# A change to a kernel

A Trainium2 kernel in Tile for eight cores. Each change is traced through the code before it is run; then its result is given, and at the end why.

## The inputs

From the reference program:

~~~python
D_MODEL = 1024
BATCH = 1
SEQ = 512
DEPTH = 1
HEAD_DIM = 64
BRANCH_WIDTH = D_MODEL // 2
N_BRANCHES = 4
Q_BLOCK = 128
FOX_HEADS = BRANCH_WIDTH // HEAD_DIM
LRU_BLOCKS = 8
LRU_BLOCK_DIM = BRANCH_WIDTH // LRU_BLOCKS
CONV_WIDTH = 4
LRU_C = 8.0
NSA_HEADS = BRANCH_WIDTH // HEAD_DIM
NSA_KV_HEADS = 2
NSA_GROUP = NSA_HEADS // NSA_KV_HEADS
NSA_KV_WIDTH = NSA_KV_HEADS * HEAD_DIM
CMP_BLOCK = 32
CMP_STRIDE = 16
CMP_HIDDEN = 2 * HEAD_DIM
SLC_BLOCK = 64
SLC_TOPK = 16
SLC_LOCAL = 2
SLC_FORCE_SCORE = 1e6
WINDOW = 512
SG_CHUNK = 128
SG_GROUPS = 8
SG_GROUP_DIM = BRANCH_WIDTH // SG_GROUPS
NORM_EPS = 1e-6
NEG_INF = -1e30
kernel_name = "hybrid_fox_rglru_nsa_sgmlp_block"
~~~

The reference program's inputs, by name, type and shape, before any split over the cores:

~~~text
x: bfloat16 [1, 512, 1024]
norm_g: bfloat16 [1, 1024]
w_in: bfloat16 [1, 1024, 10528]
b_forget: bfloat16 [1, 8]
qn_a: bfloat16 [1, 64]
kn_a: bfloat16 [1, 64]
conv_w: bfloat16 [1, 4, 512]
conv_b: bfloat16 [1, 512]
w_rg_a: bfloat16 [1, 8, 64, 64]
b_rg_a: bfloat16 [1, 512]
w_rg_x: bfloat16 [1, 8, 64, 64]
b_rg_x: bfloat16 [1, 512]
lru_lambda: bfloat16 [1, 512]
qn_c: bfloat16 [1, 64]
kn_c: bfloat16 [1, 64]
cmp_pos: bfloat16 [1, 32, 64]
cmp_k_w1: bfloat16 [1, 2048, 128]
cmp_k_w2: bfloat16 [1, 128, 64]
cmp_v_w1: bfloat16 [1, 2048, 128]
cmp_v_w2: bfloat16 [1, 128, 64]
ln_v_g: bfloat16 [1, 512]
w_spatial: bfloat16 [1, 8, 128, 128]
b_spatial: bfloat16 [1, 8, 128]
w_branch: bfloat16 [1, 4, 512, 1024]
w_out: bfloat16 [1, 1024, 1024]
~~~

## The kernel

This version passes the check below.

~~~python
from concourse import mybir, bass
G = [list(range(8))]
ALL = ("core_a", "core_b", "hbm")
BF = mybir.dt.bfloat16
F32 = mybir.dt.float32
ACT = mybir.ActivationFunctionType
OP = mybir.AluOpType
AX = mybir.AxisListType
EPS = 1e-6
NEG = -1e30
C = dict(qa=0, ka=512, va=1024, fa=1536, ga=1544, xb=2056, gb=2568, qc=3080, kcc=3592, vcc=3720,
         ksc=3848, vsc=3976, kwc=4104, vwc=4232, gate=4360, gc=4384, ud=4896, vd=5408, gd=5920, mg=6432)
def input_shard_spec():
    return {
        "b_forget": (None, ALL),
        "conv_w": (None, None, ALL),
        "conv_b": (None, ALL),
        "w_rg_a": (None, ALL, None, None),
        "b_rg_a": (None, ALL),
        "w_rg_x": (None, ALL, None, None),
        "b_rg_x": (None, ALL),
        "lru_lambda": (None, ALL),
        "ln_v_g": (None, ALL),
        "w_spatial": (None, ALL, None, None),
        "b_spatial": (None, ALL, None),
        "w_branch": (None, None, None, ALL),
    }
def kernel(tc, ins, outs):
    nc = tc.nc
    out = outs[0]
    act = nc.scalar.activation
    V, P, PE = nc.vector, nc.gpsimd, nc.tensor
    LNEXP, EXPTANH, GELU = "natural_log_exp_and_others", "exp_and_others", "gelu_and_others"
    from contextlib import ExitStack
    with ExitStack() as es:
        ET = mybir.EngineType
        es.enter_context(tc.manual_schedule(engines={ET.Activation, ET.DVE, ET.Pool, ET.PE}))
        pool = es.enter_context(tc.sbuf_pool(name="sb", bufs=1))
        rot = es.enter_context(tc.sbuf_pool(name="rot", bufs=2))
        zp = es.enter_context(tc.psum_pool(name="zp", bufs=2))
        sp = es.enter_context(tc.psum_pool(name="sp", bufs=3))
        tp = es.enter_context(tc.psum_pool(name="tp", bufs=2))
        yp = es.enter_context(tc.psum_pool(name="yp", bufs=1))
        def T(shape, dt, name):
            return pool.tile(shape, dt, name=name)
        def Z(name="z"):
            return zp.tile([128, 512], F32, name="z")
        col = lambda ap: ap.rearrange("(p o) -> p o", o=1)
        aset = nc.scalar.preload_act_table_set
        xs = T([128, 4, 1024], BF, "xs")
        xv = ins["x"][0].rearrange("(t p) d -> p t d", p=128)
        aset(LNEXP)
        gR = T([8, 128], BF, "gR")
        nc.sync.dma_start(out=gR[:], in_=ins["norm_g"][0].rearrange("(k d) -> k d", d=128))
        for t in range(4):
            nc.sync.dma_start(out=xs[:, t, :], in_=xv[:, t, :])
        pid = nc.sync.partition_id()
        grp = pid // 4
        wv = ins["w_in"][0].rearrange("(k p) c -> p k c", p=128)
        def seg(tile, off, name, idx=None):
            base = C[name]
            src = wv[:, :, base:base + 512] if idx is None else wv[:, :, base:base + 128]
            i = pid if idx is None else idx
            nc.sync.dma_start(out=tile[:, :, off:off + 64], in_=src[:, :, bass.ds(i * 64, 64)])
        q4 = pid % 4
        wE = T([128, 8, 128], BF, "wE")
        nc.sync.dma_start(out=wE[:, :, 0:64], in_=wv[:, :, C["kcc"]:C["kwc"] + 128][:, :, bass.ds((q4 + (q4 * 3) // 8) * 128 + grp * 64, 64)])
        seg(wE, 64, "xb")
        wA = T([128, 8, 128], BF, "wA"); seg(wA, 0, "qa"); seg(wA, 64, "qc")
        wK = T([128, 8, 164], BF, "wK"); seg(wK, 0, "vd"); seg(wK, 68, "va")
        nc.sync.dma_start(out=wK[:, :, 132:164], in_=wv[:, :, C["vsc"]:C["vwc"] + 128][:, :, bass.ds((q4 // 2) * 256 + (q4 % 2) * 32 + grp * 64, 32)])
        wg24 = T([128, 8, 24], BF, "wg24")
        nc.sync.dma_start(out=wg24[:], in_=wv[:, :, C["gate"]:C["gate"] + 24])
        wf8 = T([128, 8, 8], BF, "wf8")
        nc.sync.dma_start(out=wf8[:], in_=wv[:, :, C["fa"]:C["fa"] + 8])
        wB = T([128, 8, 128], BF, "wB"); seg(wB, 0, "ka"); seg(wB, 64, "ud")
        w1 = T([128, 8, 128], BF, "w1")
        for h, w in enumerate(("cmp_k_w1", "cmp_v_w1")):
            nc.sync.dma_start(out=w1[64 * h:64 * h + 64], in_=ins[w][0].rearrange("(s d) h -> d s h", d=64)[:, bass.ds(q4 * 8, 8), :])
        posT = T([128, 8], BF, "posT")
        for h in range(2):
            nc.sync.dma_start(out=posT[64 * h:64 * h + 64, :], in_=ins["cmp_pos"][0].rearrange("s d -> d s")[:, bass.ds(q4 * 8, 8)])
        w2 = T([128, 128], BF, "w2")
        nc.sync.dma_start(out=w2[:, 0:64], in_=ins["cmp_k_w2"][0])
        nc.sync.dma_start(out=w2[:, 64:128], in_=ins["cmp_v_w2"][0])
        wsp = T([128, 128], BF, "wsp")
        nc.sync.dma_start(out=wsp[:], in_=ins["w_spatial"][0, 0])
        bsp = T([1, 128], BF, "bsp")
        nc.sync.dma_start(out=bsp[:], in_=ins["b_spatial"][0, 0:1, :])
        knr = T([32, 64], BF, "knr")
        nc.sync.dma_start(out=knr[:], in_=ins["kn_c"][0:1, :].broadcast_to([32, 64]))
        lng = T([128, 64], BF, "lng")
        nc.sync.dma_start(out=lng[:], in_=ins["ln_v_g"][0:1, :].broadcast_to([128, 64]))
        wD = T([128, 8, 128], BF, "wD")
        wC = T([128, 8, 128], BF, "wC")
        def load_dc():
            V.memset(wD[0:1, 0, 0:1], 0.0)
            seg(wD, 0, "gb")
            seg(wD, 64, "gd")
            seg(wC, 0, "ga")
            seg(wC, 64, "gc")
        wM = {}
        def load_m(n, gate=True):
            t = T([128, 8, 128], BF, f"wM{n}")
            if gate:
                V.memset(t[0:1, 0, 0:1], 0.0)
            b = C["mg"] + n * 1024
            nc.sync.dma_start(out=t[:], in_=wv[:, :, b:b + 1024][:, :, bass.ds(pid * 128, 128)])
            wM[n] = t
        wb = T([128, 4, 4, 128], BF, "wb")
        def load_wb():
            V.memset(wb[0:1, 0, 0, 0:1], 0.0)
            nc.sync.dma_start(out=wb[:].rearrange("p n j c -> p n (j c)"),
                              in_=ins["w_branch"][0].rearrange("n (p j) c -> p n (j c)", j=4))
        quarter = pid % 4
        wo = T([128, 8, 256], BF, "wo")
        xsl = T([128, 256], BF, "xsl")
        wo8 = T([128, 8, 128], BF, "wo8")
        xs8 = T([128, 2, 128], BF, "xs8")
        def load_wo():
            V.memset(wo[0:1, 0, 0:1], 0.0)
            wov = ins["w_out"][0].rearrange("(k p) c -> p k c", p=128)
            nc.sync.dma_start(out=wo[:], in_=wov[:, :, bass.ds(quarter * 256, 256)])
            nc.sync.dma_start(out=xsl[:], in_=ins["x"][0][256:512, :][bass.ds((pid // 4) * 128, 128), bass.ds(quarter * 256, 256)])
            nc.sync.dma_start(out=wo8[:], in_=wov[:, :, bass.ds(pid * 128, 128)])
            nc.sync.dma_start(out=xs8[:], in_=ins["x"][0][0:256, :].rearrange("(t p) c -> p t c", p=128)[:, :, bass.ds(pid * 128, 128)])
        pidv = nc.vector.partition_id()
        q4v = pidv % 4
        zer = T([128, 512], BF, "zer")
        V.memset(zer[:], 0.0)
        ident = T([128, 128], BF, "ident")
        P.memset(ident[:], 1.0)
        P.affine_select(out=ident[:], in_=ident[:], pattern=[[-1, 128]], compare_op=OP.is_equal, fill=0.0,
                        base=0, channel_multiplier=1)
        c_eps = T([128, 1], F32, "c_eps")
        V.memset(c_eps[:], EPS)
        c_one = T([128, 1], F32, "c_one")
        V.memset(c_one[:], 1.0)
        c_tiny = T([128, 1], F32, "c_tiny")
        V.memset(c_tiny[:], 1e-35)
        ones3 = T([2, 128], BF, "ones3")
        V.memset(ones3[:], -1.0)
        c_nh = T([128, 1], F32, "c_nh")
        V.memset(c_nh[:], -0.5)
        fsel = T([64, 4], F32, "fsel")
        V.memset(fsel[:], 0.0)
        V.memset(fsel[:, 2:4], 1.0)
        flag = T([64, 4], F32, "flag")
        kvall = T([64, 8, 512], BF, "kvall")
        vall = T([128, 8, 128], BF, "vall")
        bsta = T([128, 8, 24], F32, "bsta")
        hall = T([128, 8, 62], F32, "hall")
        ybdall = T([128, 2, 4, 512], BF, "ybdall")
        yacall = [T([128, 2, 4, 256], BF, f"yacall{h}") for h in range(2)]
        mTs = {1: T([128, 8, 128], BF, "mT1")}
        yall2 = [T([128, 4, 128], BF, f"yall2{q}") for q in range(2)]
        mT2 = [T([128, 8, 128], BF, f"mT2{q}") for q in range(2)]
        fall2 = [T([128, 8, 128], BF, f"fall2{q}") for q in range(2)]
        fall = {1: T([128, 8, 256], BF, "fall1")}
        cc = es.enter_context(tc.collective(replica_groups=G, sems=15,
                                            shared_outs=[t[:] for t in (kvall, vall, bsta, hall, ybdall, *yacall, mTs[1], fall[1], *yall2, *mT2, *fall2)]))
        sems = list(cc.sems)
        def send(dst, srcs, **kw):
            sem = sems.pop(0)
            for d, s_ in srcs:
                cc.remote_dma_broadcast_einops(d, s_, remote_sem=sem, **kw)
            cc.wait_inc(sem, 16 * len(srcs), acquire=[dst])
        bones = T([128, 128], BF, "bones")
        P.memset(bones[:], 0.0)
        P.memset(bones[0:64, 0:64], 1.0 / 64)
        P.memset(bones[64:128, 64:128], 1.0 / 64)
        ld = P.dma_start
        g4 = T([128, 3], BF, "g4")
        ld(out=g4[0:64, 1:2], in_=col(ins["kn_a"][0]))
        ld(out=g4[64:128, 1:2], in_=col(ins["kn_c"][0]))
        ld(out=g4[0:64, 2:3], in_=col(ins["kn_c"][0]))
        ld(out=g4[64:128, 2:3], in_=col(ins["kn_c"][0]))
        ld(out=g4[0:64, 0:1], in_=col(ins["qn_a"][0]))
        ld(out=g4[64:128, 0:1], in_=col(ins["qn_c"][0]))
        gain = T([128, 3], F32, "gain")
        warm = zp.tile([128, 512], F32, name="z")
        for i in range(4):
            PE.matmul(warm[:], lhsT=zer[:, 0:128], rhs=zer[:], start=True, stop=True)
        for i in range(3):
            PE.matmul(warm[:], lhsT=zer[:, 0:128], rhs=zer[:], start=True, stop=True)
        gp = sp.tile([128, 8], BF, name="s")
        PE.transpose(gp[:], gR[:], ident[0:8, 0:8])
        gT = T([128, 8], BF, "gT")
        V.tensor_copy(gT[:], gp[:])
        gTf = T([128, 8], F32, "gTf")
        V.tensor_copy(gTf[:], gp[:])
        xnT = T([128, 8, 512], BF, "xnT")
        ss = T([128, 4], F32, "ss")
        rs = T([128, 4], F32, "rs")
        xn = T([128, 4, 1024], BF, "xn")
        sq = T([128, 4, 1024], BF, "sq")
        zE, zA = warm, Z()
        def ss_act(t):
            act(sq[:, t, :], xs[:, t, :], ACT.Square, accum_out=ss[:, t:t + 1])
        def ss_dve(t):
            V.scalar_tensor_tensor(out=sq[:, t, :], in0=xs[:, t, :], scalar=1.0, in1=xs[:, t, :], op0=OP.mult, op1=OP.mult,
                                   accum_out=ss[:, t:t + 1])
        def rstd(a, b):
            act(rs[:, a:b], ss[:, a:b], ACT.Ln, scale=1.0 / 1024, bias=c_eps[:])
            act(rs[:, a:b], rs[:, a:b], ACT.Exp, scale=-0.5)
        def scale(t):
            V.tensor_scalar_mul(xn[:, t, :], xs[:, t, :], rs[:, t:t + 1])
        def warmup(n, m=128):
            for _ in range(n):
                PE.matmul(dummy[:, 0:m], lhsT=zer[:, 0:128], rhs=zer[:, 0:m], start=True, stop=True)
        xps = {}
        def trans(t, pl=None):
            xp = tp.tile([128, 8, 128], BF, name="pT") if pl is None else pl.tile([128, 8, 128], BF, name="s")
            for k in range(8):
                PE.transpose(xp[:, k, :], xn[:, t, k * 128:(k + 1) * 128], ident[:])
            xps[t] = xp
        def xcopy(t, ks=range(8)):
            a, b = ks[0], ks[-1] + 1
            V.tensor_tensor(out=xnT[:, a:b, t * 128:(t + 1) * 128], in0=xps[t][:, a:b, :],
                            in1=gT[:, a:b].unsqueeze(2).to_broadcast([128, b - a, 128]), op=OP.mult)
        def half_ab(t, ps, w):
            for k in range(8):
                PE.matmul(ps[:, 128 * t:128 * t + 128], lhsT=w[:, k, :], rhs=xnT[:, k, 128 * t:128 * t + 128],
                          start=(k == 0), stop=(k == 7), skip_group_check=True)
        def baf(t):
            half_ab(t, zE, wE)
            half_ab(t, zA, wA)
        dummy = sp.tile([128, 512], F32, name="s")
        def xcopy_act(t, ks):
            for k in ks:
                act(xnT[:, k, t * 128:(t + 1) * 128], xps[t][:, k, :], ACT.Copy, scale=gTf[:, k:k + 1])
        ss_act(0)
        rstd(0, 1)
        scale(0)
        ss_dve(2)
        ss_act(1)
        rstd(1, 2)
        warmup(8)
        trans(0)
        scale(1)
        xcopy(0)
        warmup(8)
        trans(1)
        ss_act(3)
        rstd(2, 4)
        xcopy_act(1, range(8))
        scale(2)
        scale(3)
        half_ab(0, zE, wE)
        trans(2, sp)
        trans(3, sp)
        half_ab(0, zA, wA)
        xcopy(2)
        xcopy(3)
        baf(1)
        kT = T([128, 512], BF, "kT")
        qT = T([128, 512], BF, "qT")
        q2T = T([64, 512], BF, "q2T")
        sqs, nrm = {}, {}
        def qk_sq(h):
            c = slice(256 * h, 256 * h + 256)
            s2 = rot.tile([128, 512], BF, name="s2", bufs=2)
            act(s2[:, 0:256], zA[:, c], ACT.Square)
            act(s2[:, 256:512], zE[:, c], ACT.Square)
            sqs[h] = s2
        def qk_ms(h):
            pm = sp.tile([128, 512], F32, name="s")
            PE.matmul(pm[:], lhsT=bones[:], rhs=sqs[h][:], start=True, stop=True)
            rr = rot.tile([128, 512], F32, name="rr")
            act(rr[:], pm[:], ACT.Ln, bias=c_eps[:])
            act(rr[:, 0:256], rr[:, 0:256], ACT.Exp, scale=-0.5)
            act(rr[0:64, 256:512], rr[0:64, 256:512], ACT.Exp, scale=flag[0:64, 1:2])
            nrm[h] = rr
        kvm = T([64, 512], BF, "kvm")
        def qk_out(h):
            c = slice(256 * h, 256 * h + 256)
            V.scalar_tensor_tensor(out=kvm[:, c], in0=zE[0:64, c], scalar=flag[0:64, 3:4], in1=nrm[h][0:64, 256:512], op0=OP.mult, op1=OP.mult)
            V.scalar_tensor_tensor(out=qT[:, c], in0=zA[:, c], scalar=gain[:, 0:1], in1=nrm[h][:, 0:256], op0=OP.mult, op1=OP.mult)
        def q2_out(h):
            c = slice(256 * h, 256 * h + 256)
            P.tensor_copy(q2T[:, c], qT[64:128, c])
        V.tensor_copy(flag[0:64, 0:1], fsel[:, bass.ds(q4v, 1)])
        V.tensor_scalar_mul(flag[0:64, 1:2], flag[0:64, 0:1], -0.5)
        V.tensor_scalar(flag[0:64, 2:3], g4[0:64, 2:3], -1.0, flag[0:64, 0:1], OP.add, OP.mult)
        V.tensor_scalar_add(flag[0:64, 3:4], flag[0:64, 2:3], 1.0)
        qk_sq(0)
        baf(2)
        qk_ms(0)
        V.tensor_scalar_mul(gain[:, 0:1], g4[:, 0:1], 0.125)
        V.tensor_copy(gain[:, 1:3], g4[:, 1:3])
        baf(3)
        maskn = T([128, 128], BF, "maskn")
        P.memset(maskn[:], 0.0)
        P.affine_select(out=maskn[:], in_=maskn[:], pattern=[[-1, 128]], compare_op=OP.is_ge, fill=NEG,
                        base=0, channel_multiplier=1)
        tri = T([128, 512], BF, "tri")
        P.memset(tri[:], 1.0)
        P.affine_select(out=tri[:], in_=tri[:], pattern=[[1, 512]], compare_op=OP.is_ge, fill=0.0,
                        base=0, channel_multiplier=-1)
        bfg = T([128, 1], BF, "bfg")
        ld(out=bfg[:], in_=ins["b_forget"][0:1, 0:1].broadcast_to([128, 1]))
        lam = T([128, 1], BF, "lam")
        cw = T([128, 5], BF, "cw")
        ld(out=cw[64:128, 0:4], in_=ins["conv_w"][0].rearrange("j c -> c j"))
        wrg = T([128, 128], BF, "wrg")
        for u in range(2):
            r = slice(64 * u, 64 * u + 64)
            ld(out=cw[r, 4:5], in_=col(ins["conv_b"][0]))
            ld(out=lam[r, :], in_=col(ins["lru_lambda"][0]))
            ld(out=wrg[r, 0:64], in_=ins["w_rg_a"][0, 0])
            ld(out=wrg[r, 64:128], in_=ins["w_rg_x"][0, 0])
        brg = T([128, 2], BF, "brg")
        bh = T([128, 2], F32, "bh")
        for u in range(2):
            r = slice(64 * u, 64 * u + 64)
            ld(out=brg[r, 0:1], in_=col(ins["b_rg_a"][0]))
            ld(out=brg[r, 1:2], in_=col(ins["b_rg_x"][0]))
        onesr = T([1, 64], BF, "onesr")
        V.memset(onesr[:], 1.0)
        rowm = T([2, 1], F32, "rowm")
        P.memset(rowm[:], 0.0)
        P.affine_select(out=rowm[:], in_=rowm[:], pattern=[[0, 1]], compare_op=OP.not_equal, fill=-1.0,
                        base=-1, channel_multiplier=1)
        F = {}
        X = {}
        def op(name, *args):
            def reg(f):
                F[name] = lambda: f(*args)
                return f
            return reg
        xbp = T([128, 515], BF, "xbp")
        V.memset(xbp[64:128, 0:3], 0.0)
        zgs = T([128, 33 * 16], BF, "zgs")
        V.memset(zgs[:, 512:528], 0.0)
        kcT = T([128, 32], BF, "kcT")
        V.memset(kcT[:], 0.0)
        lk = T([128, 5], F32, "lk")
        cwf = T([128, 5], F32, "cwf")
        bff = T([128, 1], F32, "bff")
        cd = T([128, 4, 64], BF, "cd")
        kf = T([128, 4, 68], F32, "kf")
        vdz, fg = kf[:, :, 0:64], kf[:, :, 64:67]
        vat = T([128, 4, 64], BF, "vat")
        vh = T([128, 4, 32], BF, "vh")
        gt = T([128, 4, 3], F32, "gt")
        gv = T([128, 4, 64], F32, "gv")
        gu = T([128, 512], BF, "gu")
        bst = T([128, 4, 6], F32, "bst")
        ksw = T([128, 512], BF, "ksw")
        vsw = T([128, 4, 128], BF, "vsw")
        tb = T([128, 8, 31], BF, "tb")
        gbase = (pidv // 4) * 4
        def YAC():
            if "yac" not in X:
                X["yac"] = yp.tile([128, 512], F32, name="y")
                PE.matmul(X["yac"][:], lhsT=zer[:, 0:128], rhs=zer[:], start=True, stop=True, skip_group_check=True)
            return X["yac"]
        cm01 = T([128, 4, 32], F32, "cm01")
        cmneg = T([128, 4, 32], F32, "cmneg")
        @op("cms")
        def _():
            P.memset(cm01[:], 1.0)
            P.affine_select(out=cm01[:], in_=cm01[:], pattern=[[128, 4], [-16, 32]], compare_op=OP.is_ge, fill=0.0,
                            base=-31, channel_multiplier=1)
            P.memset(cmneg[:], 0.0)
            P.affine_select(out=cmneg[:], in_=cmneg[:], pattern=[[128, 4], [-16, 32]], compare_op=OP.is_ge, fill=NEG,
                            base=-31, channel_multiplier=1)
        op("sq1", 1)(qk_sq)
        op("ms1", 1)(qk_ms)
        for h in range(2):
            op(f"qo{h}", h)(qk_out)
            op(f"q2{h}", h)(q2_out)
        @op("rr1")
        def _():
            pass
        @op("skv")
        def _():
            send(kvall[:], [(kvall[:], kvm[:])], repeat="R p f -> S p R f")
        @op("ksw")
        def _():
            for u in range(2):
                V.tensor_copy(ksw[64 * u:64 * u + 64, :], kvall[:, bass.ds(gbase + 2 + u, 1), :].rearrange("p o f -> p (o f)"))
        @op("zgs")
        def _():
            for u in range(2):
                V.tensor_copy(zgs[64 * u:64 * u + 64, 0:512], kvall[:, bass.ds(gbase + u, 1), :].rearrange("p o f -> p (o f)"))
        @op("tb")
        def _():
            V.tensor_tensor(out=tb[:], in0=zgs[:, bass.ds(q4v * 8, 496)].rearrange("p (j s) -> p s j", s=16)[:, 0:8, :],
                            in1=posT[:].unsqueeze(2).to_broadcast([128, 8, 31]), op=OP.add)
        def hid(a):
            X[f"h{a}"] = h = (tp.tile([128, 512], F32, name="pT") if a else sp.tile([128, 512], F32, name="s"))
            for s in range(8):
                PE.matmul(h[:, 0:31], lhsT=w1[a:a + 64, s, :], rhs=tb[a:a + 64, s, :], start=(s == 0), stop=(s == 7))
        op("hkv", 0)(hid)
        op("hv", 64)(hid)
        hpart = T([128, 2, 31], F32, "hpart")
        @op("hp")
        def _():
            for a in range(2):
                V.tensor_copy(hpart[:, a, :], X[f"h{64 * a}"][:, 0:31])
        @op("sh")
        def _():
            send(hall[:], [(hall[:], hpart[:].rearrange("p a j -> p (a j)"))], repeat="R p f -> S p R f")
        sqB = T([64, 512], BF, "sqB")
        rrB = T([64, 512], F32, "rrB")
        def zB(h):
            if h == 0:
                X["zB"] = yp.tile([128, 512], F32, name="y")
            for k in range(4 * h, 4 * h + 4):
                PE.matmul(X["zB"][:], lhsT=wB[:, k, :], rhs=xnT[:, k, :], start=(k == 0), stop=(k == 7))
        op("zB0", 0)(zB)
        op("zB1", 1)(zB)
        @op("sqB")
        def _():
            act(sqB[:], X["zB"][0:64, :], ACT.Square)
        @op("msB")
        def _():
            X["pB"] = sp.tile([128, 512], F32, name="s")
            PE.matmul(X["pB"][0:64, :], lhsT=bones[0:64, 0:64], rhs=sqB[:], start=True, stop=True)
        @op("rrB")
        def _():
            act(rrB[:], X["pB"][0:64, :], ACT.Ln, bias=c_eps[0:64, :])
            act(rrB[:], rrB[:], ACT.Exp, scale=-0.5)
        @op("ko")
        def _():
            V.scalar_tensor_tensor(out=kT[0:64, :], in0=X["zB"][0:64, :], scalar=gain[0:64, 1:2], in1=rrB[:], op0=OP.mult, op1=OP.mult)
        op("GELU", GELU)(aset)
        op("LN2", LNEXP)(aset)
        @op("gu")
        def _():
            act(gu[64:128, :], X["zB"][64:128, :], ACT.Gelu)
        @op("wkg")
        def _():
            V.tensor_copy(wK[:, :, 64:67], wg24[:].rearrange("p k (s h) -> p k s h", h=8)[:, :, :, bass.ds(pidv, 1)].rearrange("p k s o -> p k (s o)"))
            V.tensor_copy(wK[:, :, 67:68], wf8[:, :, bass.ds(pidv, 1)])
            V.tensor_copy(bff[:], bfg[:])
        def ktile(h):
            X[f"K{h}"] = ps = sp.tile([128, 512], F32, name="s")
            for t in (2 * h, 2 * h + 1):
                for k in range(8):
                    PE.matmul(ps[:, 164 * (t % 2):164 * (t % 2) + 164], lhsT=xnT[:, k, t * 128:(t + 1) * 128], rhs=wK[:, k, :],
                              start=(k == 0), stop=(k == 7), skip_group_check=True)
        def kcopy(h):
            pv_ = X[f"K{h}"][:, 0:328].rearrange("p (t c) -> p t c", t=2)
            V.tensor_copy(vh[:, 2 * h:2 * h + 2, :], pv_[:, :, 132:164])
            V.tensor_copy(kf[:, 2 * h:2 * h + 2, :], pv_[:, :, 0:68])
            V.tensor_copy(vat[:, 2 * h:2 * h + 2, :], pv_[:, :, 68:132])
        for h in range(2):
            op(f"K{h}", h)(ktile)
            op(f"ky{h}", h)(kcopy)
        @op("svh")
        def _():
            send(vall[:], [(vall[:], vh[:].rearrange("p t c -> p (t c)"))], repeat="R p f -> S p R f")
        @op("vsw")
        def _():
            V.tensor_copy(vsw[:].rearrange("p t (q c) -> p q t c", q=4),
                          vall[:, bass.ds(gbase, 4), :].rearrange("p q (t c) -> p q t c", c=32))
        fls = T([128, 3, 4], F32, "fls")
        fsp = T([128, 2, 4, 2], BF, "fsp")
        chi = T([2, 512], BF, "chi")
        caug = T([2, 512], BF, "caug")
        @op("fl0")
        def _():
            V.tensor_scalar(fls[:, 0, :], kf[:, :, 67], bff[:], 0.0, OP.add, OP.min)
        @op("flA")
        def _():
            act(fls[:, 1, :], kf[:, :, 67], ACT.Abs, bias=bff[:])
            act(fls[:, 1, :], fls[:, 1, :], ACT.Exp, scale=-1.0)
            act(fls[:, 1, :], fls[:, 1, :], ACT.Ln, bias=c_one[:])
        @op("fl1")
        def _():
            ls = fls[:, 2, :]
            lsb = ls.unsqueeze(2).to_broadcast([128, 4, 2])
            V.tensor_sub(ls, fls[:, 0, :], fls[:, 1, :])
            V.tensor_copy(fsp[:, 0], lsb)
            V.tensor_tensor(out=fsp[:, 1], in0=lsb, in1=fsp[:, 0], op=OP.subtract)
        @op("fcp")
        def _():
            X["fc"] = fc = sp.tile([128, 512], F32, name="s")
            for t in range(4):
                for h in range(2):
                    PE.matmul(fc[0:2, 128 * t:512], lhsT=fsp[:, h, t, :], rhs=tri[:, 0:512 - 128 * t], start=(t == 0 and h == 0), stop=True,
                              skip_group_check=True)
        @op("chi")
        def _():
            V.tensor_copy(chi[:], X["fc"][0:2, :])
        @op("caug")
        def _():
            V.scalar_tensor_tensor(out=caug[:], in0=chi[:], scalar=rowm[:], in1=X["fc"][0:2, :], op0=OP.mult, op1=OP.add)
        @op("gt")
        def _():
            act(gt[:], fg, ACT.Tanh, scale=0.5)
        @op("gts")
        def _():
            V.tensor_scalar(gt[:], gt[:], 1.0, 0.5, OP.add, OP.mult)
        @op("gv")
        def _():
            act(gv[:], vdz, ACT.Gelu)
        @op("bst")
        def _():
            for t in range(4):
                V.bn_stats(out=bst[:, t, :], in_=gv[:, t, :])
        @op("sbs")
        def _():
            send(bsta[:], [(bsta[:], bst[:].rearrange("p t s -> p (t s)"))], repeat="R p f -> S p R f")
        xc = T([128, 256], BF, "xc")
        rt = T([128, 512], F32, "rt")
        thr = rt[:, 0:256]
        tl = T([128, 256], F32, "tl")
        thi = T([128, 256], F32, "thi")
        a2 = T([128, 256], F32, "a2")
        la = T([128, 256], F32, "la")
        hc = T([128, 1], F32, "hc")
        hb = T([64, 512], F32, "hb")
        @op("lk1")
        def _():
            V.tensor_scalar_mul(lk[:, 0:1], lam[:], -1.0)
            V.tensor_tensor(out=lk[:, 1:2], in0=lk[:, 0:1], in1=lam[:], op=OP.min)
        @op("lkA")
        def _():
            act(lk[:, 1:2], lk[:, 1:2], ACT.Exp)
            act(lk[:, 1:2], lk[:, 1:2], ACT.Ln, bias=c_one[:])
        @op("lk2")
        def _():
            V.scalar_tensor_tensor(out=lk[:, 2:3], in0=lk[:, 0:1], scalar=0.0, in1=lk[:, 1:2], op0=OP.max, op1=OP.add)
            V.tensor_scalar_mul(lk[:, 3:4], lk[:, 2:3], -4.0)
            V.tensor_scalar_mul(lk[:, 4:5], lk[:, 2:3], -8.0)
        @op("cwp")
        def _():
            V.tensor_copy(cwf[64:128, :], cw[64:128, :])
            V.tensor_copy(cwf[0:64, 4:5], cw[0:64, 4:5])
            V.tensor_scalar_mul(bh[:], brg[:], 0.5)
        @op("cd")
        def _():
            for j in range(4):
                P.tensor_scalar_mul(cd[64:128, j, :], ident[64:128, 64:128], cwf[64:128, j:j + 1])
        @op("xbp")
        def _():
            V.tensor_copy(xbp[64:128, 3:515], zE[64:128, :])
        @op("cvp")
        def _():
            X["cv"] = cv = tp.tile([128, 512], F32, name="pT")
            for u in range(2):
                for j in range(4):
                    PE.matmul(cv[64 * u:64 * u + 64, 0:256], lhsT=cd[64:128, j, :], rhs=xbp[64:128, 256 * u + j:256 * u + j + 256],
                              start=(j == 0), stop=(j == 3), skip_group_check=True)
        @op("xc")
        def _():
            V.tensor_scalar_add(xc[:], X["cv"][:, 0:256], cwf[:, 4:5])
        @op("pr")
        def _():
            X["pr"] = pr = tp.tile([128, 512], F32, name="pT")
            for u in range(2):
                r = slice(64 * u, 64 * u + 64)
                for g in range(2):
                    c = slice(256 * g, 256 * g + 256)
                    PE.matmul(pr[r, c], lhsT=wrg[r, 64 * g:64 * g + 64], rhs=xc[r, :], start=True, stop=True, skip_group_check=True)
        @op("thr")
        def _():
            for g in range(2):
                c = slice(256 * g, 256 * g + 256)
                act(rt[:, c], X["pr"][:, c], ACT.Tanh, scale=0.5, bias=bh[:, g:g + 1])
        @op("tl")
        def _():
            act(tl[:], thr, ACT.Tanh, scale=lk[:, 3:4], bias=lk[:, 3:4])
        @op("thA")
        def _():
            V.scalar_tensor_tensor(out=thi[:], in0=rt[:, 256:512], scalar=1.0, in1=xc[:], op0=OP.add, op1=OP.mult)
        steps = [("s", 3), ("w", 3), ("s", 2), ("w", 2), ("a", 3), ("a", 2), ("s", 1), ("w", 1), ("s", 0), ("w", 0), ("a", 1), ("a", 0)]
        kswf = ksw[:]
        sk = dict(a=(kT[:], qT, 0, vat, 0, None), s=(kswf, q2T, 0, vsw, 0, 1), w=(kswf, qT, 64, vsw, 64, 2))
        S, ST, PB, PP, PT = {}, {}, {}, {}, {}
        def qk(x):
            kind, i = steps[x]
            kt, qt, r0, _, _, g = sk[kind]
            n = 128 * (i + 1)
            s = sp.tile([128, 512], F32, name="s")
            PE.matmul(s[:, n - 128:n], lhsT=ident[:], rhs=maskn[:], start=True, stop=False, skip_group_check=True)
            PE.matmul(s[:, 0:n], lhsT=qt[r0:r0 + 64, 128 * i:n], rhs=kt[r0:r0 + 64, 0:n], start=False, stop=True, skip_group_check=True)
            if g is None:
                PE.matmul(s[:, 0:n], lhsT=ones3[:], rhs=caug[:, 0:n], start=False, stop=True, skip_group_check=True)
            S[x] = s
        def mx(x):
            n = 128 * (steps[x][1] + 1)
            st = rot.tile([128, 4], F32, name="st", bufs=12)
            V.tensor_reduce(out=st[:, 0:1], in_=S[x][:, 0:n], axis=AX.X, op=OP.max, negate=True)
            ST[x] = st
        def ex(x):
            n = 128 * (steps[x][1] + 1)
            p = rot.tile([128, 512], BF, name="p", bufs=8)
            act(p[:, 0:n], S[x][:, 0:n], ACT.Exp, bias=ST[x][:, 0:1], accum_out=ST[x][:, 1:2])
            PB[x] = p
        def nm(x):
            kind, i = steps[x]
            g = sk[kind][5]
            n = 128 * (i + 1)
            p, st = PB[x], ST[x]
            V.reciprocal(st[:, 2:3], st[:, 1:2])
            if g is not None:
                V.tensor_scalar(p[:, 0:n], p[:, 0:n], st[:, 2:3], gt[:, i, g:g + 1], OP.mult, OP.mult)
            else:
                V.tensor_scalar_mul(p[:, 0:n], p[:, 0:n], st[:, 2:3])
        def tr(x):
            pp = tp.tile([128, 4, 128], BF, name="pT")
            for j in range(steps[x][1] + 1):
                PE.transpose(pp[:, j, :], PB[x][:, 128 * j:128 * j + 128], ident[:])
            PP[x] = pp
        def cp(x):
            n = steps[x][1] + 1
            pt = rot.tile([128, 4, 128], BF, name="pt", bufs=6)
            nc.scalar.copy(pt[:, 0:n, :], PP[x][:, 0:n, :])
            PT[x] = pt
        def pv(x):
            kind, i = steps[x]
            _, _, _, vt, v0, _ = sk[kind]
            ro = 0 if kind == "a" else 64
            for j in range(i + 1):
                PE.matmul(YAC()[ro:ro + 64, 128 * i:128 * i + 128], lhsT=vt[:, j, v0:v0 + 64], rhs=PT[x][:, j, :],
                          start=False, stop=True, skip_group_check=True)
        for x in range(12):
            for nm_, f in (("qk", qk), ("mx", mx), ("ex", ex), ("nm", nm), ("tr", tr), ("cp", cp), ("pv", pv)):
                op(f"{nm_}{x}", x)(f)
        op("lm2", 2)(load_m)
        op("lwb")(load_wb)
        op("lwo")(load_wo)
        op("ldc")(load_dc)
        op("lm1", 1)(load_m)
        op("lm3", 3)(load_m)
        op("lm0", 0)(load_m)
        op("EXPT", EXPTANH)(aset)
        tbd = T([128, 2, 512], BF, "tbd")
        tac = T([128, 2, 512], BF, "tac")
        gates = {1: tbd[:, 0, :], 3: tbd[:, 1, :], 0: tac[:, 0, :], 2: tac[:, 1, :]}
        zm = {}
        th = {c: T([128, 512], BF, "th" + c) for c in "DC"}
        sg = {c: T([128, 512], BF, "sg" + c) for c in "DC"}
        sC, sD = sg["C"], sg["D"]
        def half(key, w, h):
            if h == 0:
                zm[key] = Z()
            for k in range(4 * h, 4 * h + 4):
                PE.matmul(zm[key][:], lhsT=(wM[key] if w is None else w)[:, k, :], rhs=xnT[:, k, :], start=(k == 0), stop=(k == 7))
        def sa(c):
            act(th[c][:], zm[c][:], ACT.Tanh, scale=0.5)
        def sb(c):
            V.scalar_tensor_tensor(out=sg[c][:], in0=th[c][:], scalar=1.0, in1=zm[c][:], op0=OP.add, op1=OP.mult)
        def mt(n):
            act(gates[n], zm[n][:], ACT.Tanh, scale=0.5)
        for c, w in (("D", wD), ("C", wC)):
            op(f"z{c}0", c, w, 0)(half)
            op(f"z{c}1", c, w, 1)(half)
            op(f"s{c}a", c)(sa)
            op(f"s{c}b", c)(sb)
        for n in range(4):
            op(f"m{n}0", n, None, 0)(half)
            op(f"m{n}1", n, None, 1)(half)
            op(f"mt{n}", n)(mt)
        hx = T([128, 62], F32, "hx")
        he = T([128, 62], F32, "he")
        hs = T([128, 62], BF, "hs")
        kcz = T([32, 64], F32, "kcz")
        kss = T([32, 1], F32, "kss")
        vcs = T([32, 64], BF, "vcs")
        kc2 = T([32, 64], F32, "kc2")
        kcn = T([32, 64], BF, "kcn")
        scm = T([128, 4, 32], F32, "scm")
        cst = T([128, 2, 4], F32, "cst")
        pc = T([128, 4, 32], BF, "pc")
        pcT = T([32, 512], BF, "pcT")
        @op("hx")
        def _():
            V.tensor_reduce(out=hx[:], in_=hall[:, bass.ds((pidv // 4) * 4, 4), :].rearrange("p r f -> p f r"), axis=AX.X, op=OP.add)
        @op("he")
        def _():
            act(he[:], hx[:], ACT.Exp, scale=-1.0)
        @op("hs")
        def _():
            V.tensor_scalar_add(he[:], he[:], 1.0)
            V.reciprocal(he[:], he[:])
            V.tensor_mul(hs[:], hx[:], he[:])
        @op("kcv")
        def _():
            X["kcv"] = kcv = tp.tile([128, 512], F32, name="pT")
            for o in range(2):
                PE.matmul(kcv[0:31, 64 * o:64 * o + 64], lhsT=hs[:, 31 * o:31 * o + 31], rhs=w2[:, 64 * o:64 * o + 64], start=True, stop=True,
                          skip_group_check=True)
        @op("kc1")
        def _():
            kcv = X["kcv"]
            V.tensor_copy(kcz[0:31, :], kcv[0:31, 0:64])
            V.tensor_copy(vcs[0:31, :], kcv[0:31, 64:128])
            V.scalar_tensor_tensor(out=kc2[0:31, :], in0=kcz[0:31, :], scalar=1.0 / 64, in1=kcz[0:31, :], op0=OP.mult, op1=OP.mult,
                                   accum_out=kss[0:31, :])
            V.tensor_scalar_add(kss[0:31, :], kss[0:31, :], EPS)
        @op("kpow")
        def _():
            P.tensor_tensor(out=kss[0:31, :], in0=kss[0:31, :], in1=c_nh[0:31, :], op=OP.pow)
        @op("kcn")
        def _():
            V.scalar_tensor_tensor(out=kcn[0:31, :], in0=kcz[0:31, :], scalar=kss[0:31, :], in1=knr[0:31, :], op0=OP.mult, op1=OP.mult)
        @op("kcp")
        def _():
            X["kcp"] = kcp = tp.tile([128, 128], BF, name="pT")
            PE.transpose(kcp[0:64, 0:31], kcn[0:31, :], ident[0:31, 0:31])
        @op("kct")
        def _():
            V.tensor_copy(kcT[0:64, 0:31], X["kcp"][0:64, 0:31])
        @op("sc")
        def _():
            X["sc"] = sc = tp.tile([128, 512], F32, name="pT")
            for i in range(4):
                PE.matmul(sc[:, 32 * i:32 * i + 32], lhsT=q2T[:, 128 * i:128 * i + 128], rhs=kcT[0:64, :], start=True, stop=True,
                          skip_group_check=True)
        @op("scm")
        def _():
            V.tensor_tensor(out=scm[:], in0=X["sc"][:, 0:128].rearrange("p (i c) -> p i c", i=4), in1=cmneg[:], op=OP.add)
            V.tensor_reduce(out=cst[:, 0, :], in_=scm[:], axis=AX.X, op=OP.max)
            V.tensor_tensor(out=scm[:], in0=scm[:], in1=cst[:, 0, :].unsqueeze(2).to_broadcast([128, 4, 32]), op=OP.subtract)
        @op("sce")
        def _():
            act(scm[:], scm[:], ACT.Exp)
        @op("cst")
        def _():
            V.tensor_mul(scm[:], scm[:], cm01[:])
            V.tensor_reduce(out=cst[:, 1, :], in_=scm[:], axis=AX.X, op=OP.add)
            V.tensor_scalar_max(cst[:, 1, :], cst[:, 1, :], 1e-30)
            V.reciprocal(cst[:, 1, :], cst[:, 1, :])
            V.tensor_mul(cst[:, 1, :], cst[:, 1, :], gt[:, :, 0])
            V.tensor_tensor(out=pc[:], in0=scm[:], in1=cst[:, 1, :].unsqueeze(2).to_broadcast([128, 4, 32]), op=OP.mult)
        @op("pcp")
        def _():
            X["pcp"] = pcp = tp.tile([128, 1024], BF, name="pT")
            for i in range(4):
                PE.transpose(pcp[0:32, 128 * i:128 * i + 128], pc[:, i, :], ident[:])
        @op("pct")
        def _():
            V.tensor_copy(pcT[:], X["pcp"][0:32, 0:512])
        @op("pvc")
        def _():
            PE.matmul(YAC()[64:128, :], lhsT=vcs[0:31, :], rhs=pcT[0:31, :], start=False, stop=True, skip_group_check=True)
        yac = T([128, 512], BF, "yac")
        ybd = T([128, 512], BF, "ybd")
        @op("a2e")
        def _():
            act(a2[:], thr, ACT.Exp, scale=lk[:, 4:5], bias=lk[:, 4:5])
        @op("a2m")
        def _():
            V.scalar_tensor_tensor(out=a2[:], in0=a2[:], scalar=1.0, in1=tl[:], op0=OP.add, op1=OP.mult)
        @op("a2l")
        def _():
            act(a2[:], a2[:], ACT.Ln, scale=-1.0, bias=c_tiny[:])
        @op("a2x")
        def _():
            act(a2[:], a2[:], ACT.Exp, scale=0.5)
        @op("a2t")
        def _():
            P.tensor_mul(a2[:], a2[:], thi[:])
        @op("la")
        def _():
            act(la[:], thr, ACT.Exp, scale=lk[:, 3:4], bias=lk[:, 3:4])
        @op("hb")
        def _():
            V.tensor_tensor_scan(out=hb[:, 0:256], data0=la[0:64, :], data1=a2[0:64, :], initial=0.0, op0=OP.mult, op1=OP.add)
            V.tensor_copy(hc[64:128, :], hb[:, 255:256])
            V.tensor_tensor_scan(out=hb[:, 256:512], data0=la[64:128, :], data1=a2[64:128, :], initial=hc[64:128, 0:1], op0=OP.mult, op1=OP.add)
        @op("yb")
        def _():
            V.scalar_tensor_tensor(out=ybd[0:64, :], in0=hb[:], scalar=0.25, in1=sD[0:64, :], op0=OP.mult, op1=OP.mult)
        bst2 = T([128, 4, 48], F32, "bst2")
        mv = T([128, 4, 2], F32, "mv")
        ri = T([128, 4], F32, "ri")
        vn = T([128, 4, 64], BF, "vn")
        gd2 = T([128, 512], BF, "gd2")
        wT = T([128, 128], BF, "wT")
        @op("bst2")
        def _():
            P.tensor_copy(bst2[:].rearrange("p t (r s) -> p t r s", s=6), bsta[:].rearrange("p r (t s) -> p t r s", s=6))
        @op("mv")
        def _():
            for t in range(4):
                V.bn_aggr(out=mv[:, t, :], in_=bst2[:, t, :])
            V.tensor_scalar_add(ri[:], mv[:, :, 1], EPS)
        @op("rip")
        def _():
            P.tensor_tensor(out=ri[:], in0=ri[:], in1=c_nh[:, 0:1].to_broadcast([128, 4]), op=OP.pow)
        @op("gvs")
        def _():
            for t in range(4):
                P.tensor_scalar(gv[:, t, :], gv[:, t, :], mv[:, t, 0:1], ri[:, t:t + 1], OP.subtract, OP.mult)
        @op("vn")
        def _():
            P.tensor_tensor(out=vn[:], in0=gv[:], in1=lng[:].unsqueeze(1).to_broadcast([128, 4, 64]), op=OP.mult)
        @op("gd2")
        def _():
            P.tensor_mul(gd2[64:128, :], gu[64:128, :], sD[64:128, :])
        @op("wtp")
        def _():
            X["wtp"] = wtp = tp.tile([128, 128], BF, name="pT")
            PE.transpose(wtp[:], wsp[:], ident[:])
        @op("wtc")
        def _():
            V.tensor_tensor(out=wT[:], in0=X["wtp"][:], in1=tri[:, 0:128], op=OP.mult)
        @op("mixp")
        def _():
            X["mix"] = mix = Z()
            PE.matmul(mix[64:128, :], lhsT=onesr[:], rhs=bsp[:].unsqueeze(1).to_broadcast([1, 4, 128]), start=True, stop=True, skip_group_check=True)
            for t in range(4):
                PE.matmul(mix[64:128, 128 * t:128 * t + 128], lhsT=vn[:, t, :], rhs=wT[:], start=False, stop=True, skip_group_check=True)
        @op("yd")
        def _():
            V.scalar_tensor_tensor(out=ybd[64:128, :], in0=X["mix"][64:128, :], scalar=0.5, in1=gd2[64:128, :], op0=OP.mult, op1=OP.mult)
        REP = dict(repeat="R (a j) f -> S (R a) j f", sizes={"j": 4})
        bdsem = sems.pop(0)
        mbd, mfin = {}, {}
        @op("gb")
        def _():
            cc.remote_dma_broadcast_einops(ybdall[:, 0], ybd[0:64, :], remote_sem=bdsem, **REP)
        @op("gd")
        def _():
            cc.remote_dma_broadcast_einops(ybdall[:, 1], ybd[64:128, :], remote_sem=bdsem, **REP)
            cc.wait_inc(bdsem, 32, acquire=[ybdall[:]])
        def gate(r, c):
            V.scalar_tensor_tensor(out=yac[r, c], in0=X["yac"][r, c], scalar=0.5, in1=sC[r, c], op0=OP.mult, op1=OP.mult)
        op("g1", slice(0, 128), slice(256, 512))(gate)
        op("g0", slice(64, 128), slice(0, 256))(gate)
        op("ga1", slice(0, 64), slice(128, 256))(gate)
        op("ga0", slice(0, 64), slice(0, 128))(gate)
        @op("s1")
        def _():
            send(yacall[1][:], [(yacall[1][:, n], yac[64 * n:64 * n + 64, 256:512]) for n in range(2)], **REP)
        @op("s0")
        def _():
            send(yacall[0][:, 1], [(yacall[0][:, 1], yac[64:128, 0:256])], **REP)
        def sa_(q):
            send(yall2[q][:], [(yall2[q][:], yac[0:64, 128 * q:128 * q + 128])], **REP)
        def proj_bd(h):
            c = slice(256 * h, 256 * h + 256)
            X[f"bd{h}"] = ps = Z()
            for b, n in enumerate((1, 3)):
                for j in range(4):
                    PE.matmul(ps[:, 256 * b:256 * b + 256], lhsT=wb[:, n, j, :], rhs=ybdall[:, b, j, c], start=(j == 0), stop=(j == 3),
                              skip_group_check=True)
        def post_bd(h):
            c = slice(256 * h, 256 * h + 256)
            m = T([128, 2, 256], BF, f"mb{h}")
            V.scalar_tensor_tensor(out=m[:], in0=tbd[:, :, c], scalar=1.0, in1=X[f"bd{h}"][:].rearrange("p (b f) -> p b f", b=2), op0=OP.add, op1=OP.mult)
            o = T([128, 256], BF, f"mbd{h}")
            V.tensor_add(o[:], m[:, 0, :], m[:, 1, :])
            mbd[h] = o
        def proj(h, b):
            X[f"p{b}{h}"] = ps = Z()
            for j in range(4):
                PE.matmul(ps[:, 0:256], lhsT=wb[:, 2 * b, j, :], rhs=yacall[h][:, b, j, :], start=(j == 0), stop=(j == 3))
        def post(h, b):
            m = T([128, 256], BF, f"ma{h}{b}")
            V.scalar_tensor_tensor(out=m[:], in0=tac[:, b, 256 * h:256 * h + 256], scalar=1.0, in1=X[f"p{b}{h}"][:, 0:256], op0=OP.add, op1=OP.mult)
            if b == 1:
                o = T([128, 256], BF, f"mac{h}")
                V.tensor_add(o[:], m[:], mbd[h][:])
                mbd[h] = o
            else:
                o = T([128, 2, 4, 128], BF, f"mfin{h}")
                dup = lambda a: a[:].rearrange("p (b t) -> p b t", b=2).unsqueeze(2).to_broadcast([128, 2, 4, 128])
                V.tensor_tensor(out=o[:], in0=dup(m), in1=dup(mbd[h]), op=OP.add)
                mfin[h] = o
        for h in (0, 1):
            op(f"pbd{h}", h)(proj_bd)
            op(f"pbm{h}", h)(post_bd)
            op(f"pc{h}", h, 1)(proj)
            op(f"pcm{h}", h, 1)(post)
        op("pa1", 1, 0)(proj)
        op("pam1", 1, 0)(post)
        @op("a2a")
        def _():
            send(mTs[1][:], [(mTs[1][:], mfin[1][:].rearrange("p b q t -> p (b q) t"))], rearrange="R p S t -> S p R t")
        @op("fn1")
        def _():
            X["fn1"] = fp = Z()
            for k in range(8):
                PE.matmul(fp[:, 0:256], lhsT=mTs[1][:, k, :], rhs=wo[:, k, :], start=(k == 0), stop=(k == 7))
        fin1 = T([128, 256], BF, "fin1")
        @op("fnm1")
        def _():
            V.scalar_tensor_tensor(out=fin1[:], in0=X["fn1"][:, 0:256], scalar=0.5, in1=xsl[:], op0=OP.mult, op1=OP.add)
        @op("f1")
        def _():
            send(fall[1][:], [(fall[1][:], fin1[:])], repeat="R p f -> S p R f")
        @op("o1")
        def _():
            ov = out[0].rearrange("(h t p) c -> h p t c", p=128, t=2)
            fv = fall[1][:].rearrange("p (t q) c -> p t (q c)", q=4)
            nc.sync.dma_start(out=ov[1], in_=fv)
        mq = {q: T([128, 128], BF, f"mq{q}") for q in range(2)}
        finq = {q: T([128, 128], BF, f"finq{q}") for q in range(2)}
        def proj_q(q):
            X[f"pq{q}"] = ps = Z()
            for j in range(4):
                PE.matmul(ps[:, 0:128], lhsT=wb[:, 0, j, :], rhs=yall2[q][:, j, :], start=(j == 0), stop=(j == 3))
        def post_q(q):
            c = slice(128 * q, 128 * q + 128)
            V.scalar_tensor_tensor(out=mq[q][:], in0=tac[:, 0, c], scalar=1.0, in1=X[f"pq{q}"][:, 0:128], op0=OP.add, op1=OP.mult)
            V.tensor_add(mq[q][:], mq[q][:], mbd[0][:, c])
        def send_m(q):
            send(mT2[q][:], [(mT2[q][:], mq[q][:])], repeat="R p f -> S p R f")
        def final_q(q):
            X[f"fq{q}"] = fp = Z()
            for k in range(8):
                PE.matmul(fp[:, 0:128], lhsT=mT2[q][:, k, :], rhs=wo8[:, k, :], start=(k == 0), stop=(k == 7))
        def fin_q(q):
            V.scalar_tensor_tensor(out=finq[q][:], in0=X[f"fq{q}"][:, 0:128], scalar=0.5, in1=xs8[:, q, :], op0=OP.mult, op1=OP.add)
        def send_f(q):
            send(fall2[q][:], [(fall2[q][:], finq[q][:])], repeat="R p f -> S p R f")
        def out_q(q):
            ov = out[0][128 * q:128 * q + 128, :]
            fv = fall2[q][:].rearrange("p r c -> p (r c)")
            for t in range(2):
                (nc.sync if t else nc.scalar).dma_start(out=ov[64 * t:64 * t + 64, :], in_=fv[64 * t:64 * t + 64, :])
        for q in (0, 1):
            for nm_, f in (("sa", sa_), ("pq", proj_q), ("pqm", post_q), ("sm", send_m), ("fq", final_q), ("fqm", fin_q), ("sf", send_f), ("oq", out_q)):
                op(f"{nm_}{q}", q)(f)
        order = ("ldc wkg xbp zB0 sq1 qo0 cms ms1 zB1 rr1 cwp q20 lk1 K1 cd lkA qo1 sqB K0 lk2 "
                 "ky1 skv q21 lm0 lm1 lm3 lm2 lwb msB lwo ky0 cvp rrB svh fl0 zD0 xc flA zgs ksw "
                 "pr GELU tb wtp zD1 wtc ko thr hkv vsw qk0 fl1 qk1 gv thA hv tl zC0 bst gu "
                 "hp sbs gt mx0 sh LN2 fcp mx1 zC1 chi a2e gts la caug ex0 a2m hx ex1 qk4 bst2 "
                 "nm0 a2l qk5 mv he a2x tr0 hs rip EXPT qk3 nm1 kcv a2t mx4 cp0 gvs sDa tr1 kc1 "
                 "pv0 ex4 sDb cp1 qk2 mx5 m10 sCa nm4 gd2 ex5 mx3 tr4 nm5 ex3 qk7 kpow pv1 mx2 vn "
                 "cp4 tr5 qk11 kcn ex2 mx7 m11 nm3 cp5 nm2 ex7 pv5 mx11 mt1 kcp tr2 sCb qk8 ex11 qk6 "
                 "mx8 pv4 cp2 kct mx6 sc ex8 m30 nm7 ex6 scm tr7 pv2 nm6 sce tr3 cp7 m31 cst cp3 "
                 "pv3 mt3 mixp hb pcp m00 yd qk10 yb m20 mx10 gb gd pct ex10 nm8 pvc nm10 tr8 m01 "
                 "cp8 g1 nm11 s1 pv8 qk9 mt0 m21 mx9 ex9 nm9 tr11 tr6 mt2 pv7 pbd1 cp11 cp6 tr9 pv6 "
                 "pbm1 pc1 cp9 pv9 tr10 pv11 g0 pa1 cp10 pcm1 s0 pv10 ga0 pbd0 ga1 sa0 pam1 sa1 pbm0 pc0 "
                 "a2a pq1 pcm0 pq0 pqm1 pqm0 fn1 sm1 sm0 fnm1 f1 fq1 fq0 fqm1 sf1 fqm0 sf0 o1 oq1 oq0 ")
        for name in order.split():
            F[name]()
~~~

## The check

Each version is built for the chip and then run in the instruction-level simulator with its race detector on. The run must end, and the outputs must be finite and agree with the reference within bounds. A version can fail by a data race, a semaphore race, a deadlock, NaN or inf, wrong values, a read of memory that it has not written, or a refusal by the build. The simulator fills memory that was never written with NaN and refuses most reads of bytes that still belong to an earlier tile. Tile gives a tile its slot at its first write; tiles of one tag take their slots in the order in which the code first writes them, while other ready work may be reordered; a deadlock over slots is found when the kernel is built.

## Change 1, to the kernel above

~~~diff
--- before.py
+++ after.py
@@ -919,17 +919,28 @@
         for q in (0, 1):
             for nm_, f in (("sa", sa_), ("pq", proj_q), ("pqm", post_q), ("sm", send_m), ("fq", final_q), ("fqm", fin_q), ("sf", send_f), ("oq", out_q)):
                 op(f"{nm_}{q}", q)(f)
-        order = ("ldc wkg xbp zB0 sq1 qo0 cms ms1 zB1 rr1 cwp q20 lk1 K1 cd lkA qo1 sqB K0 lk2 "
-                 "ky1 skv q21 lm0 lm1 lm3 lm2 lwb msB lwo ky0 cvp rrB svh fl0 zD0 xc flA zgs ksw "
-                 "pr GELU tb wtp zD1 wtc ko thr hkv vsw qk0 fl1 qk1 gv thA hv tl zC0 bst gu "
-                 "hp sbs gt mx0 sh LN2 fcp mx1 zC1 chi a2e gts la caug ex0 a2m hx ex1 qk4 bst2 "
-                 "nm0 a2l qk5 mv he a2x tr0 hs rip EXPT qk3 nm1 kcv a2t mx4 cp0 gvs sDa tr1 kc1 "
-                 "pv0 ex4 sDb cp1 qk2 mx5 m10 sCa nm4 gd2 ex5 mx3 tr4 nm5 ex3 qk7 kpow pv1 mx2 vn "
-                 "cp4 tr5 qk11 kcn ex2 mx7 m11 nm3 cp5 nm2 ex7 pv5 mx11 mt1 kcp tr2 sCb qk8 ex11 qk6 "
-                 "mx8 pv4 cp2 kct mx6 sc ex8 m30 nm7 ex6 scm tr7 pv2 nm6 sce tr3 cp7 m31 cst cp3 "
-                 "pv3 mt3 mixp hb pcp m00 yd qk10 yb m20 mx10 gb gd pct ex10 nm8 pvc nm10 tr8 m01 "
-                 "cp8 g1 nm11 s1 pv8 qk9 mt0 m21 mx9 ex9 nm9 tr11 tr6 mt2 pv7 pbd1 cp11 cp6 tr9 pv6 "
-                 "pbm1 pc1 cp9 pv9 tr10 pv11 g0 pa1 cp10 pcm1 s0 pv10 ga0 pbd0 ga1 sa0 pam1 sa1 pbm0 pc0 "
-                 "a2a pq1 pcm0 pq0 pqm1 pqm0 fn1 sm1 sm0 fnm1 f1 fq1 fq0 fqm1 sf1 fqm0 sf0 o1 oq1 oq0 ")
+        order = ("ldc wkg xbp zB0 cms sq1 qo0 zB1 lk1 q20 ms1 cwp lkA K0 cd rr1 lk2 K1 ky0 sqB "
+                 "qo1 msB ky1 q21 cvp rrB skv lm3 svh fl0 lm1 zC0 xc flA ko pr GELU fl1 zC1 zgs "
+                 "ksw wtp thr fcp tb wtc qk3 gv chi hkv tl hv vsw zD0 gt gu caug LN2 gts hp "
+                 "zD1 thA sh bst lm0 mx3 sbs qk5 a2e lm2 yz lwb ex3 a2m hx a2l qk0 bst2 mx5 he "
+                 "qk4 a2x nm3 ex5 a2t mx0 tr3 EXPT qk1 mv f3 nm5 rip cp3 hs tr5 sCa pv3 f1 cp5 "
+                 "gvs sCb sDa kcv pv5 ex0 kc1 m10 la nm0 qk2 sDb kpow tr0 m11 vn mx2 cp0 kcn gd2 "
+                 "ex2 lwo hb kcp m30 mt1 m31 nm2 yb tr2 kct gb mx1 mt3 pv0 sc cp2 m00 mx4 ex1 "
+                 "scm ex4 pv2 m01 nm1 sce nm4 tr1 cst mt0 tr4 qk6 cp1 qk8 qk9 cp4 pv1 mixp mx8 mx9 "
+                 "ex8 mx6 pcp ex9 nm8 pv4 ex6 yd tr8 m20 cp8 nm6 gd nm9 pv8 qk7 pct qk11 mx7 pvc "
+                 "mx11 tr6 ex7 tr9 g1 qk10 ex11 nm7 s1 m21 cp6 nm11 cp9 mx10 pv9 tr7 ex10 pbd1 mt2 fz "
+                 "nm10 cp7 pc1 pbm1 pv7 pv6 tr11 tr10 g0 pa1 cp11 pcm1 s0 cp10 pv11 pv10 pbd0 ga0 ga1 sa0 "
+                 "pam1 sa1 f1 pbm0 a2a pc0 pq1 pcm0 f1 pq0 pqm1 pqm0 fn1 sm1 sm0 f2 fnm1 f1 fq1 fq0 "
+                 "fqm1 sf1 fqm0 sf0 o1 oq1 oq0 ")
+        def fill(n):
+            for _ in range(n):
+                PE.matmul((X["late"][0:64, :] if "late" in X else YAC()[0:64, :]), lhsT=zer[:, 0:64], rhs=zer[:], start="late" in X, stop=True,
+                          skip_group_check=True)
+        @op("fz")
+        def _():
+            X["late"] = sp.tile([128, 512], F32, name="s")
+        op("yz")(YAC)
+        for n in range(1, 13):
+            op(f"f{n}", n)(fill)
         for name in order.split():
             F[name]()
~~~

### Trace

1. The hunks, in order.
 - The `order` string is replaced: the same operations are permuted, with `yz`, `fz`, `f1`, `f2`, `f3` inserted. It touches the tags `z` (2 slots), `s` (3), `pT` (2), `y` (1), the rotating `p`, `pt`, `st`, and the sends' semaphores.
 - `fill(n)` adds n matmuls of `zer` into rows 0:64 of `X["late"]`, or of `YAC()` if that is absent.
 - `fz` makes `X["late"]` in tag `s`.
 - `yz` registers `YAC`.
 - `for n in range(1, 13): op(f"f{n}", n)(fill)` registers `f1` to `f12`.

2. Operands of the fill. `lhsT=zer[:, 0:64]` and `rhs=zer[:]` are both bf16 SBUF with K=128, M=64, N=512; the output is 64 partitions × 512 fp32, which is one bank. Before `late` exists, `start=False` adds zero to `yac`. The Trainium skill's PSUM page says a matmul without the first flag adds where the written bit is set, and `YAC` first covers all 128 rows with `start=True`. Adding zero changes no value. With `late`, `start=True` overwrites a tile nobody reads. Both are legal.

3. Does `yz` take the `y` slot while `zB` is in use? The readers of `zB` are `sqB` (`sqB ... qo1 msB`), `ko` (`flA ko pr`) and `gu` (`gt gu caug`). All stand before `yz`, which comes after `lm2`. The slot can be handed over.

4. Tag `s` (3 slots).
 - `K0`, `K1`, `msB` are read by `ky0`, `ky1`, `rrB`.
 - Then come `fcp`, `qk3`, `hkv`. `qk5` takes `fcp`'s slot after `caug`, `qk0` takes `hkv`'s after `hp`, and `qk4` takes `qk3`'s after `ex3`.
 - `qk1` follows `ex5`, `qk2` follows `ex0`, and `qk6 qk8 qk9` follow `ex2`, `ex1`, `ex4`.
 - `qk7` and `qk11` follow `ex8`, `ex9` and `ex6`; `qk10` follows `ex7`.
 - `late` is first written at the `f1` after `sa1`, beyond `ex10`. No cycle is found.

5. Tag `z` (2 slots).
 - `zC` and `zD` follow `qo1`, the last reader of `zA` and `zE`.
 - `m10` follows `sCb`; `m30` follows `sDb`; `m00` follows `mt1`; `mixp` follows `mt3`; `m20` follows `mt0`; `pbd1` follows `yd`; `pc1` follows `mt2`.
 - `pa1` follows `pbm1`; `pbd0` follows `pcm1`; `pc0` follows `pam1`; `pq1` follows `pbm0`; `pq0` follows `pcm0`.
 - `fn1` follows `pqm1`, `fq1` follows `pqm0`, and `fq0` follows `fnm1`. Every reader precedes the reuse.

6. Tag `pT` (2 slots). The run is `cvp`/`xc`, `pr`/`thr`, `wtp`/`wtc`, `hv`/`hp`, `tr3`/`cp3`, `tr5`/`cp5`, `kcv`/`kc1`, `tr0`/`cp0`, `kcp`/`kct`, `tr2`/`cp2`, `sc`/`scm`, `tr1`/`cp1`, `tr4`/`cp4`, `pcp`/`pct`, `tr8`/`cp8`, `tr6`/`cp6`, `tr9`/`cp9`, `tr7`/`cp7`. Each third allocation follows the reader of the first: `sc` comes after `kct`, and `tr4` after `scm`. The last ones, `tr11 tr10`, come after `cp9` and `cp7`.

7. Data order.
 - `caug` precedes `qk5`, the first step of kind `a`; `ksw` precedes `qk3`; `gts` precedes `nm3`.
 - `la` precedes `hb`, and `sDb` precedes `yb` and `gd2`.
 - `pv` of steps 0 to 5 and `pvc` all precede `g1`; `pv8`, `pv9`, `pv7`, `pv6` precede `g0`; `pv11` and `pv10` precede `ga0` and `ga1`.
 - `gv` and `gu` lie between `GELU` and `LN2`; `a2l` and `a2x` precede `EXPT`. The table sets fit the functions as before.

8. New names: who held `f1` before the loop? The decorator is `F[name] = lambda: f(*args)`, a plain dictionary store. Earlier, `@op("f1")` stored
 `send(fall[1][:], [(fall[1][:], fin1[:])], repeat="R p f -> S p R f")`.
 The loop at the end runs with n=1 and stores `F["f1"] = fill(1)` over it. The loop runs before `F[name]()` is called, so the later definition holds for every `f1`. The names `f2` to `f12` meet no earlier operation: `fl0`, `fl1`, `fq0`, `fcp` and `fn1` are spelled differently.

9. What the `f1` entries now do. `order` names `f1` after `pv3`, after `sa1`, after `pcm0` and after `fnm1`. The first runs a zero matmul into `yac`; the other three run zero matmuls into `late`. The one after `fnm1` was meant to broadcast `fin1`. No other operation does so: `fin1` is written by `fnm1` and read nowhere else.

10. Writers of `fall[1]`. The tile `fall1` [128, 8, 256] appears in `shared_outs`, in the lost send, and in `o1`. There is no memset of it. Every core runs this same code, so no peer writes it remotely either. Its `cc.wait_inc(sem, 16, acquire=[dst])` is lost too.

11. The reader remains: `o1` runs `nc.sync.dma_start(out=ov[1], in_=fv)` with `fv` over all of `fall[1]`, that is 128 × 8 × 256 bf16 elements, and writes output rows 256 to 511. Those bytes have no writer on any schedule. In the simulator unwritten memory holds NaN, so the read is of never-written bytes, and the output half would carry NaN if the read itself were let through.

12. Semaphores. The sends are `skv`, `svh`, `sbs`, `sh`, `bdsem`, `s1`, `s0`, `sa0`, `sa1`, `a2a`, `sm1`, `sm0`, `sf1`, `sf0`: 14 of the 15, with one unused. Pops occur in one code order on all cores, so increments and waits stay paired. No wait is left without its increment, hence no hang from this.

13. Weighing. The slots, the permuted order and the fill operands close. The name collision does not: it is certain on every schedule, and its first effect is `o1` reading `fall[1]`, which nothing has written. NaN in the output is the same fault seen one step later. The forecast is a read of unwritten memory, with NaN in the output as the alternative reading.

Verdict before the run: it reads memory that it has not written, or goes out of bounds (chance of passing: 3 in 100).

### Result

The version read memory that it had not written, or went out of bounds.

~~~text
concourse.bass_interp.WorkerFailure: Worker process crashed during simulation: 1 (exit code 1), 2 (exit code 1), 3 (exit code 1), 4 (exit code 1), 5 (exit code 1), 6 (exit code 1), 7 (exit code 1), 8 (exit code 1)
Worker 1 raised RuntimeError: Attempt to read data for sbuf tensor fall1_200 (id: 51) accessed memory that's uninitialized
(The other workers' errors are in this exception's `raised`, and on stderr.)
~~~

## Trying a fix

Steps 8 to 11 found it: `op(f"f{n}", n)(fill)` at n=1 replaces the send in `F["f1"]`, so `o1` reads unwritten `fall[1]`, the message's `fall1_200`. The fills need their own names, `fi1` to `fi12`; only the `f1` after `fnm1` stays a send.

~~~diff
--- before.py
+++ after.py
@@ -924,5 +924,5 @@
                  "ksw wtp thr fcp tb wtc qk3 gv chi hkv tl hv vsw zD0 gt gu caug LN2 gts hp "
                  "zD1 thA sh bst lm0 mx3 sbs qk5 a2e lm2 yz lwb ex3 a2m hx a2l qk0 bst2 mx5 he "
-                 "qk4 a2x nm3 ex5 a2t mx0 tr3 EXPT qk1 mv f3 nm5 rip cp3 hs tr5 sCa pv3 f1 cp5 "
+                 "qk4 a2x nm3 ex5 a2t mx0 tr3 EXPT qk1 mv fi3 nm5 rip cp3 hs tr5 sCa pv3 fi1 cp5 "
                  "gvs sCb sDa kcv pv5 ex0 kc1 m10 la nm0 qk2 sDb kpow tr0 m11 vn mx2 cp0 kcn gd2 "
                  "ex2 lwo hb kcp m30 mt1 m31 nm2 yb tr2 kct gb mx1 mt3 pv0 sc cp2 m00 mx4 ex1 "
@@ -931,5 +931,5 @@
                  "mx11 tr6 ex7 tr9 g1 qk10 ex11 nm7 s1 m21 cp6 nm11 cp9 mx10 pv9 tr7 ex10 pbd1 mt2 fz "
                  "nm10 cp7 pc1 pbm1 pv7 pv6 tr11 tr10 g0 pa1 cp11 pcm1 s0 cp10 pv11 pv10 pbd0 ga0 ga1 sa0 "
-                 "pam1 sa1 f1 pbm0 a2a pc0 pq1 pcm0 f1 pq0 pqm1 pqm0 fn1 sm1 sm0 f2 fnm1 f1 fq1 fq0 "
+                 "pam1 sa1 fi1 pbm0 a2a pc0 pq1 pcm0 fi1 pq0 pqm1 pqm0 fn1 sm1 sm0 fi2 fnm1 f1 fq1 fq0 "
                  "fqm1 sf1 fqm0 sf0 o1 oq1 oq0 ")
         def fill(n):
@@ -942,5 +942,5 @@
         op("yz")(YAC)
         for n in range(1, 13):
-            op(f"f{n}", n)(fill)
+            op(f"fi{n}", n)(fill)
         for name in order.split():
             F[name]()
~~~

`f1` again broadcasts `fin1` into `fall[1]` and announces its count before `o1`. It runs once, so the sends take 15 semaphores, exactly the number requested. The other entries remain zero matmuls, and no `fi` name was registered earlier. Slots and data order recount cleanly. The remaining risk is a fault in the permuted order, or in the fills into `yac` and `late`, that the missing send hid. Chance of passing: 88 in 100.

The patched version passed the check.

The run confirms that fills under names of their own, and one `f1` kept as the send, clear the refused read and the check; the patched version was not run on a chip. The patch cures the fault, adds no ordering beyond what the restored send and its wait bring, and keeps the other fills and the new order. The two hunks of `order` and the loop's were tested only together. `op` itself still accepts a repeated name without complaint.

## Why change 1 failed

The rule is that of a plain dictionary: of two registrations under one name, the later holds for every lookup, and the lookups come only when the loop over `order.split()` runs. Before the change each name was registered once, which protected the send.

A chip would be harmed: by the code, `o1` would store whatever SBUF held there as half of the output (not run).

The trace in hindsight. The forecast was right. Steps 8 to 11 decided it, and they hold. Step 7's "The table sets fit the functions as before" rests partly on set contents that are not fully printed. The first result settles the choice left open in step 13: the read itself is refused before any NaN reaches the output. That version was built and reached the simulator, so steps 4 to 6 were already borne out as to deadlock over slots; its run said nothing of the output values. The patched version keeps the order of operations and passes, so the permuted order, the slots and the fills hid no second fault that the check finds. With the send back, all 15 semaphores are taken.

To carry over. When a change registers generated names in a dispatch table such as `F`, compare every generated name with those already stored; a replaced send leaves its destination without a writer while the reader remains.
